# A change to a kernel

A Trainium2 kernel in Tile. Each change is traced through the code before it is run; then its result is given, and at the end why.

## The inputs

From the reference program:

~~~python
D_MODEL = 1024
BATCH = 1
SEQ = 512
DEPTH = 1
DEC_BATCH = 1
DEC_SEQ = 2048
PAST_LEN = 128
HEAD_DIM = 64
DIFF_HEADS = D_MODEL // (4 * HEAD_DIM)
DIFF_VDIM = 2 * HEAD_DIM
DIFF_WIDTH = DIFF_HEADS * DIFF_VDIM
SWA_HEADS = D_MODEL // (2 * HEAD_DIM)
SWA_KV_HEADS = SWA_HEADS // 4
SWA_GROUP = SWA_HEADS // SWA_KV_HEADS
SWA_WIDTH = SWA_HEADS * HEAD_DIM
MIX_WIDTH = DIFF_WIDTH + SWA_WIDTH
WINDOW = 128
BLOCK = 128
QBLOCK = 128
N_EXPERTS = 16
EXPERT_FF = 1024
CAPACITY_FACTOR = 2
ROPE_THETA = 10000.0
EPS = 1e-6
W_DQ = DIFF_HEADS * 2 * HEAD_DIM
W_DK = DIFF_HEADS * 2 * HEAD_DIM
W_DV = DIFF_WIDTH
W_SQ = SWA_HEADS * HEAD_DIM
W_SK = SWA_KV_HEADS * HEAD_DIM
W_SV = SWA_KV_HEADS * HEAD_DIM
IN_WIDTH = W_DQ + W_DK + W_DV + W_SQ + W_SK + W_SV
kernel_name = "hymba_diff_band_gqa_expert_choice_encoder"
_drawn_inputs = setup_inputs
def setup_inputs(seed: int = 0) -> dict:
    key = jax.random.key(seed)
    ks = jax.random.split(key, 24)
    f32 = jnp.float32
    nrm = lambda k, shape, s: jax.random.normal(k, shape, f32) * s
    gain = lambda k, shape: 1.0 + 0.05 * jax.random.normal(k, shape, f32)
    return {
        "x_prompt": nrm(ks[0], (BATCH, SEQ, D_MODEL), 1.0),
        "x_sample": nrm(ks[1], (DEC_BATCH, DEC_SEQ, D_MODEL), 1.0),
        "attn_norm": gain(ks[2], (DEPTH, D_MODEL)),
        "w_in": nrm(ks[3], (DEPTH, D_MODEL, IN_WIDTH), D_MODEL ** -0.5),
        "diff_q_norm": gain(ks[4], (DEPTH, HEAD_DIM)),
        "diff_k_norm": gain(ks[5], (DEPTH, HEAD_DIM)),
        "lambda_q1": nrm(ks[6], (DEPTH, HEAD_DIM), 0.1),
        "lambda_k1": nrm(ks[7], (DEPTH, HEAD_DIM), 0.1),
        "lambda_q2": nrm(ks[8], (DEPTH, HEAD_DIM), 0.1),
        "lambda_k2": nrm(ks[9], (DEPTH, HEAD_DIM), 0.1),
        "diff_subln": gain(ks[10], (DEPTH, DIFF_VDIM)),
        "swa_q_norm": gain(ks[11], (DEPTH, HEAD_DIM)),
        "swa_k_norm": gain(ks[12], (DEPTH, HEAD_DIM)),
        "swa_sink": nrm(ks[13], (DEPTH, SWA_HEADS), 0.5),
        "w_out": nrm(ks[14], (DEPTH, MIX_WIDTH, D_MODEL), MIX_WIDTH ** -0.5),
        "ffn_norm": gain(ks[15], (DEPTH, D_MODEL)),
        "w_router": nrm(ks[16], (DEPTH, D_MODEL, N_EXPERTS), D_MODEL ** -0.5),
        "w_gate": nrm(ks[17], (DEPTH, N_EXPERTS, D_MODEL, EXPERT_FF), D_MODEL ** -0.5),
        "w_up": nrm(ks[18], (DEPTH, N_EXPERTS, D_MODEL, EXPERT_FF), D_MODEL ** -0.5),
        "w_down": nrm(ks[19], (DEPTH, N_EXPERTS, EXPERT_FF, D_MODEL), EXPERT_FF ** -0.5),
    }
def setup_inputs(seed=0):
    import zlib
    import numpy as np
    out = dict(_drawn_inputs(seed))
    spreads = {}
    factors = {'lambda_q1': 87.24,
     'lambda_k2': 100.924,
     'swa_q_norm': 6.672,
     'swa_k_norm': 8.0,
     'swa_sink': 8.0,
     'lambda_k1': 3.313}
    for name, (base, spread) in spreads.items():
        noise = np.random.default_rng([zlib.crc32(name.encode()), seed]).standard_normal(out[name].shape)
        drawn = base * np.exp(spread * noise) if base else spread * noise
        out[name] = __import__('jax').numpy.asarray(drawn.astype(out[name].dtype))
    for name, factor in factors.items():
        out[name] = (out[name] * factor).astype(out[name].dtype)
    return out
~~~

## The kernel

This version passes the check below. Parts that the changes do not touch are left out, as marked.

~~~python
import math
from contextlib import ExitStack
import concourse.bass as bass
import concourse.tile as tile
from concourse import mybir
from concourse.masks import make_identity
F32 = mybir.dt.float32
F32R = mybir.dt.float32r
BF = mybir.dt.bfloat16
I32 = mybir.dt.int32
AF = mybir.ActivationFunctionType
OP = mybir.AluOpType
# ... lines 13 to 19 left out
NS, NP = 16, 4
NB = NS + NP
T = NB * P
HEADS = 4
# ... lines 24 to 31 left out
class Plan:
# ... lines 33 to 60 left out
    def run(s):
        n = len(s.ops)
        after = [[] for _ in range(n)]
        left = [len(o[4]) for o in s.ops]
        for i, o in enumerate(s.ops):
# ... lines 66 to 72 left out
        for _ in range(n):
# ... lines 74 to 80 left out
            t, _, i, e = best
# ... lines 82 to 92 left out
def hybrid_encoder_kernel(tc, a, out_s, out_p):
# ... lines 94 to 102 left out
    with ctx:
# ... lines 104 to 107 left out
        q_d = dram.tile([HEADS, 2, P, T], F32, name="q_d")
        k_d = dram.tile([HEADS, 2, P, T], F32, name="k_d")
# ... lines 110 to 113 left out
        n2p_d = dram.tile([NP * P, D], F32, name="n2p_d")
        rstd_all = keep.tile([P, NB], F32, name="rstd_all")
        epsx_all = keep.tile([P, NB], F32, name="epsx_all")
# ... lines 117 to 146 left out
        with ExitStack() as st:
# ... lines 148 to 241 left out
            def split_pairs(pk, q, n):
                for h in range(n):
                    nc.tensor.transpose(pk[:, h, :], q[:, h * P:(h + 1) * P], ident)
                hl = wk.tile([P, HEADS, 2, P], F32R, name="hl")
# ... lines 246 to 248 left out
            def store_pairs(dst, q, b):
                pk = ps1.tile([P, HEADS, P], F32, name="pk", tag="pk")
                hl = split_pairs(pk, q, HEADS)
# ... lines 252 to 353 left out
            def consts_1():
# ... lines 355 to 362 left out
                for i, n in enumerate(("q1", "k1", "q2", "k2")):
# ... lines 364 to 376 left out
            SQ, SV, SM, RK, RQ, M8, PS, PT, PO, BO = ({} for _ in range(10))
            for b in range(3, NB):
                end = b == NB - 1
# ... lines 380 to 399 left out
                nxt = (b + 1) % NB
# ... lines 401 to 410 left out
                if b + 2 < NB:
# ... lines 412 to 415 left out
                xr[(b + 2) % NB] = load_xr((b + 2) % NB)
                if b == NB - 3:
                    raws = [load_w(a["w_in"][3], h) for h in range(2)]
                if b == NB - 2:
# ... lines 420 to 430 left out
            sq2 = w1[:, 2 * KD * 256 + n:].rearrange("p (h r t) -> p h r t", h=HEADS, r=2)
# ... lines 432 to 436 left out
            proj(z0, X[0], wv, 512, lambda k: store_pairs(q_d, R[NB - 1, 0][0], NB - 1) if k == 7 else None)
            for k in range(KD):
                split_k(wkv, kv_raw[:, k, :], k)
            rope_b(R[NB - 1, 1])
# ... lines 441 to 455 left out
            def store_k2(b):
                pk = ps1.tile([P, HEADS, P], F32, name="pk", tag="pk")
# ... lines 458 to 469 left out
            def store_qi(b, i):
                half = [slice(r * HD, (r + 1) * HD) for r in range(2)]
                if i == 0:
                    pk = PS[b] = ps1.tile([P, HEADS, P], F32, name="pk", tag="pk")
                    for p in range(HEADS):
                        nc.tensor.transpose(pk[:, p, :], RQ[b][0][:, p * P:(p + 1) * P], ident)
                elif i == 1:
                    SQ[b] = sq2 if b % 2 else smp.tile([P, HEADS, 2, P], F32R, name="sqs", bufs=1)
# ... lines 478 to 484 left out
            def window(b):
                first, last = (0, NS - 1) if b < NS else (NS, NB - 1)
# ... lines 487 to 557 left out
            def band_o(b, g, i):
                po = PO[b, g].rearrange("p c i t -> p (c i) t")
                if i == 0:
                    o = BO[b, g] = wk.tile([P, 4, P], F32, name="bo", tag="vv" if b < NB - 1 else "t2")
# ... lines 562 to 590 left out
            def at(dt, f, *args):
                events.append((clock[0] + dt, len(events), f, args))
# ... lines 593 to 619 left out
            def band_ops(b, h):
# ... lines 621 to 638 left out
                if h % 4 == 3:
                    ops += [(40, e, d, [po], [o], r, band_o, g, i) for i, (e, d, r) in enumerate(
                        (("act", 0.55, ("vv" if b < NB - 1 else "t2", 2, o)), ("dve", 0.6, None), ("pool", 1.1, None)))]
                return ops
            def band(b):
                for h in range(8):
                    for dt, _, _, _, _, _, f, *args in band_ops(b, h):
                        at(5 * h + dt, f, b, *args)
            def drain():
                left = {(f, args) for _, _, f, args in events if f is not None}
                ops = [(40 * b + 5 * h + op[0], b, h, op) for b in range(NB - 3, NB) for h in range(8) for op in band_ops(b, h)]
                pl = Plan()
                for i, (e, d) in enumerate((("pe", 0.45), ("act", 1.0), ("dve", 1.1))):
                    pl.op(0, e, d, store_qi, NB - 1, i, w=[("q", NB - 1)])
                for _, b, h, (_, e, d, r, w, ring, f, *args) in sorted(ops, key=lambda op: op[0]):
                    if b > NB - 3 or (f, (b, *args)) in left:
# ... lines 655 to 660 left out
            store_pairs(k_d, R[NB - 1, 1][0], NB - 1)
# ... lines 662 to 665 left out
            for b in range(1, NB):
                if b + 2 < NB:
                    xr[b + 2] = load_xr(b + 2)
                if b + 1 < NB:
# ... lines 670 to 682 left out
        with ExitStack() as st:
# ... lines 684 to 707 left out
            def load_prompt(h):
                t = pp.tile([P, 6, NP * P], F32R, name="ph")
# ... lines 710 to 714 left out
                v = pp.tile([P, NP, P], F32, name="pv")
# ... lines 716 to 718 left out
            class Unit:
                small = False
                def __init__(u, n, h, i):
                    u.n, u.h, u.i, u.nb = n, h, i, NP if u.small else NS
# ... lines 723 to 818 left out
                def plan_out(u, op, v, p):
# ... lines 820 to 824 left out
                    for i, (e, d) in enumerate((("dve", 0.27), ("act", 0.3), ("dve", 0.13), ("pool", 0.5), ("dve", 0.27))):
                        op("f", e, d, u.fin, i, r=[o] if i == 0 else [], w=[f])
                    late = u.h == HEADS - 1 and u.i >= u.nb - 4
                    op("f", "pool" if late else "sp", 1.1 if late else 0.1, u.store, late, r=[f], w=[("st", u.n)])
            class Prompt(Unit):
                small = True
                def q(u):
                    u.S = pss.tile([P, 2, 512], F32, name="s", bufs=1)
                    for c in range(2):
                        u.qk(u.S[:, c], c, 0)
                def m(u):
                    u.mx = wk.tile([P, 2], F32, name="pmx")
                    nc.vector.tensor_reduce(u.mx, u.S, axis=AX, op=OP.max)
                    nc.vector.tensor_scalar(u.mx, u.mx, -SCALE, None, op0=OP.mult)
                def keys(u, c, hl, k0):
                    return prompts[u.h][0][:, c, hl]
                def values(u, kb):
                    return prompts[u.h][2][:, kb, :]
                def exp(u):
                    u.pr = [pp.tile([P, NP * P], F32, name=f"p{c}") for c in range(2)]
                    u.r = wk.tile([P, 2], F32, name="cr")
                    for c in range(2):
                        nc.scalar.activation(u.pr[c], u.S[:, c], AF.Exp, bias=u.mx[:, c:c + 1], scale=SCALE,
                                             accum_out=u.r[:, c:c + 1])
                def start(u):
                    u.q()
                    u.m()
                    at(2, u.exp)
                    at(3, u.ratio)
                    for i in range(2):
                        at(3, u.combine_p, i)
                    at(11, u.t, 0)
                    at(11, u.tc, 0)
                    at(12, u.pv, 0)
                    for i, dt in enumerate((12, 12, 14, 14, 16)):
                        at(dt, u.fin, i)
                    at(16, u.store, False)
# ... lines 862 to 874 left out
            def load_mx(b):
                tok = slice(b * P, (b + 1) * P)
                mix = mxp.tile([P, 512], F32, name="mix")
                nc.sync.dma_start(mix, do_d[tok, :])
                mixT = mxp.tile([P, 4, P], F32, name="mixT")
                nc.sync.dma_start(mixT, so_d[:, tok].rearrange("(k p) t -> p k t", p=P))
                return mix, mixT
# ... lines 882 to 887 left out
            def first_mx():
                MX[0], MX[1] = load_mx(0), load_mx(1)
                load_res(0)
            def first_t():
                MT[0] = mt_tiles()
                first["t"] = ps1.tile([P, 4, P], F32, name="cpt")
                for k in range(4):
                    nc.tensor.transpose(first["t"][:, k, :], MX[0][0][:, k * P:(k + 1) * P], ident)
            def first_split(i):
                src = first["t"] if i < 2 else MX[0][1]
# ... lines 898 to 908 left out
            H, N2, NT_, MT, MX, RT, first = ({} for _ in range(7))
# ... lines 910 to 918 left out
            stream = [(h, i) for h in range(HEADS) for i in range(NS // 4)]
# ... lines 920 to 924 left out
            late = NS * (HEADS - 1)
            for h in range(HEADS):
                for i in range(NS):
                    if h * NS + i == late + NS - 3:
                        pl.op(-1, "load", 2, first_mx, w=["mx"], r=[("st", late + j) for j in range(4)])
                        pl.op(late + NS - 4, "pe", 0.44, first_t, r=["mx"], w=["mt"], ring=("t", 1, "mt"))
                        for j, (e, d) in enumerate((("act", 0.5), ("dve", 0.6), ("act", 0.6), ("pool", 1.25))):
# ... lines 932 to 935 left out
                    if i == 3 and h + 1 < HEADS:
# ... lines 937 to 953 left out
        affp = keep.tile([P, NP, E], F32, name="affp")
        slots = keep.tile([P, NS, E], F32, name="slots")
        slotp = keep.tile([P, NP, E], F32, name="slotp")
        auxs = keep.tile([P, NS, E, 5], BF, name="auxs")
        auxp = keep.tile([P, NP, E, 5], BF, name="auxp")
# ... lines 959 to 964 left out
        affpT = tk.tile([P, NP * P], F32, name="affpT")
# ... lines 966 to 1043 left out
        for e in range(E):
            one = [((e, f), a["w_gu"][e, f]) for f in range(FC)]
            one += [((e, FC + q), a["w_dn"][e, q // 2, q % 2]) for q in range(4)]
            if e == 1:
                both = zip(one[:FC], chunks[:FC])
# ... lines 1049 to 1058 left out
        def w_split(part=None):
# ... lines 1060 to 1082 left out
        def onehot_p(x):
            x.ohp = wkE.tile([P, NP, 2 * CP], BF, name="ohp", bufs=1)
            for b in range(NP):
                nc.vector.tensor_scalar(x.ohp[:, b, :], iota_p, slotp[:, b, x.e:x.e + 1], None, op0=OP.is_equal)
        def pick(x, g0, g1):
# ... lines 1088 to 1094 left out
            for gi in range(g0, g1):
                nb = NS if gi < 2 else NP
# ... lines 1097 to 1128 left out
        with ExitStack() as st:
# ... lines 1130 to 1140 left out
                hi, lo = mt_tiles()
                pt = ps.tile([P, 4, P], F32, name="cpt")
                for k in range(4):
                    nc.tensor.transpose(pt[:, k, :], mx[0][:, k * P:(k + 1) * P], ident)
                split_w(hi[:, :4], lo[:, :4], pt)
                nc.scalar.activation(hi[:, 4:], mx[1], AF.Copy)
                nc.gpsimd.tensor_sub(lo[:, 4:], mx[1], hi[:, 4:].bitcast(F32))
                return hi, lo
            def slow(b):
                return NS <= b < NB - 1
            def split_n(b):
                src = N2[b]
                pt = ps.tile([P, KD, P], F32, name="dpt")
                for k in range(KD):
                    nc.tensor.transpose(pt[:, k, :], src[:, k * P:(k + 1) * P], ident)
                hi = wk.tile([P, KD, P], F32R, name="nth", bufs=1)
                lo = wk.tile([P, KD, P], F32R, name="ntl", bufs=1)
                split_w(hi, lo, pt)
                NT_[b] = hi, lo
            def where(b):
                return (out_s, n2s_d, b, affs) if b < NS else (out_p, n2p_d, b - NS, affp)
            def outproj(b, c):
                mh, ml = MT[b]
                cs = slice(c * 512, (c + 1) * 512)
                o = ps.tile([P, 512], F32, name="do", bufs=2)
                for k in range(KD):
                    mm3(o, mh[:, k, :], ml[:, k, :], wo[c][:, 0, k], wo[c][:, 1, k], k == 0, k == KD - 1)
                    tick(1)
                h = H[b]
                nc.vector.tensor_add(h[:, cs], o, h[:, cs])
            def norm2(b):
                out, n2d, r, aff = where(b)
                h = H[b]
                nc.sync.dma_start(out[r * P:(r + 1) * P, :], h)
                s = wk.tile([P, 3], F32, name="dst")
                n2 = tk.tile([P, D], F32, name="n2")
                nc.scalar.activation(n2, h, AF.Square, accum_out=s[:, 0:1])
                nc.vector.tensor_scalar(s[:, 1:2], s[:, 0:1], 1.0 / D, EPS, op0=OP.mult, op1=OP.add)
                pow_mhalf(s[:, 2:3], s[:, 1:2], 1)
                if slow(b):
                    nc.scalar.activation(n2, h, AF.Copy, scale=s[:, 2:3])
                    nc.gpsimd.tensor_mul(n2, n2, ffn_g)
                else:
                    nc.vector.scalar_tensor_tensor(n2, h, s[:, 2:3], ffn_g, op0=OP.mult, op1=OP.mult)
                nc.sync.dma_start(n2d[r * P:(r + 1) * P, :], n2)
                N2[b] = n2
            def router(b, pr=None):
                nh, nl = NT_[b]
                pr = small_ps() if pr is None else pr
                for j, n in enumerate((nh, nl)):
                    for k in range(KD):
                        nc.tensor.matmul(pr[:2 * E, :P], wrh[:, k].rearrange("p s e -> p (s e)"), n[:, k, :],
                                         start=(j == 0 and k == 0), stop=(j == 1 and k == KD - 1))
                lt = tk.tile([2 * E, P], F32, name="lt")
                nc.scalar.activation(lt, pr[:2 * E, :P], AF.Copy)
                RT[b] = pr, lt
            def router_2(b):
                out, n2d, r, aff = where(b)
                pr, lt = RT.pop(b)
                nc.tensor.transpose(pr[:, P:P + 2 * E], lt, ident[:2 * E, :2 * E])
                lg = tk.tile([P, E], F32, name="lg", bufs=2)
                sm = tk.tile([P, 4], F32, name="dsm", bufs=2)
                nc.vector.tensor_copy(lg, pr[:, P + E:P + 2 * E])
                nc.vector.tensor_add(lg, lg, pr[:, P:P + E])
                nc.vector.tensor_reduce(sm[:, 0:1], lg, axis=AX, op=OP.max)
                nc.vector.tensor_scalar(sm[:, 1:2], sm[:, 0:1], -1.0, None, op0=OP.mult)
                nc.scalar.activation(lg, lg, AF.Exp, bias=sm[:, 1:2], accum_out=sm[:, 2:3])
                nc.vector.reciprocal(sm[:, 3:4], sm[:, 2:3])
                nc.vector.tensor_scalar(aff[:, r, :], lg, sm[:, 3:4], None, op0=OP.mult)
                many = RT[b] = tk.tile([P, nj, E], F32, name="many", bufs=1)
                nc.vector.tensor_scalar(many, lg[:, None, :].to_broadcast([P, nj, E]), sm[:, 3:4], None, op0=OP.mult)
            def router_3(b, pt=None):
                out, n2d, r, aff = where(b)
                pt = small_ps() if pt is None else pt
                nc.tensor.transpose(pt[:Q, :P], RT.pop(b).rearrange("p j e -> p (j e)"), ident)
                nc.scalar.activation((affsT if b < NS else affpT)[:Q, r * P:(r + 1) * P], pt[:Q, :P], AF.Copy)
            bcast_row(ffn_g, a["ffn_norm"], D)
            nc.sync.dma_start(wrr, a["w_router"].rearrange("(k p) e -> p k e", p=P))
            for h in range(2):
                for k in range(4):
# ... lines 1221 to 1227 stand in the diff
                    try:
                        next(gens[0])
                    except StopIteration:
                        gens.pop(0)
# ... lines 1232 to 1248 stand in the diff
                    if slow(b - 1):
                        at(12, split_n, b - 1)
                    t = 15 if slow(b - 1) else 13
                    at(t, router, b - 1)
                    at(t + 2, router_2, b - 1)
                    if b < NS:
                        at(t + 7, router_3, b - 1)
                    if b == NS:
                        gens.append(first_sample(X[0]))
                        parts = gate_parts(affs, auxs, NS, "s")
                        at(17, router_3, b - 1)
                        at(17, slot)
                if b > NS:
                    at(1, router_3, b - 2) if b > NS + 1 else None
                    for t in SLOTS[b - NS - 1]:
                        at(t, slot)
                    at(9, next, parts, None)
                    at(14, next, parts, None)
# ... lines 1267 to 1275 stand in the diff
                    outproj(b, 0)
                if b >= 1 and not slow(b - 1):
                    split_n(b - 1)
                tick(1)
                if b + 1 < NB:
                    MT[b + 1] = split_m(MX[b + 1])
                tick(1)
                outproj(b, 1)
                norm2(b)
                if b == 1:
                    w_load()
                    w_load()
            while gens:
                slot()
        stay.close()
        pst = pool(ctx, "psT", 1, PSUM)
        def cnt_ps():
            return pst.tile([P, 512], F32, name="cnt")
        with ExitStack() as st:
            wk = wkE = pool(st, "wkE", 2)
            xp = pool(st, "xE", 2)
            ps = pool(st, "psE", 2, PSUM)
            def new_x(x):
                x.xh = xp.tile([P, KD, NT], F32R, name="xeh")
                x.xl = xp.tile([P, KD, NT], F32R, name="xel")
            def first_turn(x, q):
                if q < 4:
                    pt = ps.tile([P, 2, 2 * P], F32, name="pt0", tag=f"gu{q % 2}")
                    ks, ts = slice(2 * q, 2 * q + 2), slice(0, 2 * P)
                else:
                    pt = ps.tile([P, 4, P], F32, name="pt0", tag="dn")
                    ks, ts = slice(4 * q - 16, 4 * q - 12), slice(2 * P, NT)
                for i, k in enumerate(range(ks.start, ks.stop)):
                    for gi, (t0, n) in enumerate(groups):
                        if ts.start <= t0 < ts.stop:
                            t0 -= ts.start
                            nc.tensor.transpose(pt[:, i, t0:t0 + n], x.xes[gi][:, k * P:(k + 1) * P], ident)
                if q >= 4:
                    if q == 4:
                        x.xp = xp.tile([P, KD, 2 * CP], F32R, name="xp", bufs=1)
                        x.hp = xp.tile([P, KD, 2 * CP], F32R, name="hp", bufs=1)
                    split_w(x.xp[:, ks, :CP], x.xp[:, ks, CP:], pt[:, :, :CP])
                else:
                    split_w(x.xh[:, ks, ts], x.xl[:, ks, ts], pt)
            def turn(x, k):
                if k == 0:
                    new_x(x)
                pt = ps.tile([P, 512], F32, name="pt", bufs=1)
                for gi, (t0, n) in enumerate(groups):
                    nc.tensor.transpose(pt[:, t0:t0 + n], x.xes[gi][:, k * P:(k + 1) * P], ident)
                nc.scalar.activation(x.xh[:, k, :], pt[:, :NT], AF.Copy)
                nc.vector.tensor_sub(x.xl[:, k, :], pt[:, :NT], x.xh[:, k, :].bitcast(F32))
            def gate_up(x, f, n, mid, step):
                wh, wl = split.pop((x.e, f))
                wh = wh.rearrange("p (s k f) -> p s k f", s=2, f=P)
                wl = wl.rearrange("p (s k f) -> p s k f", s=2, f=P)
                pg = []
                for s in range(2):
                    p = ps.tile([P, 512], F32, name=f"gu{s}")
                    for k in range(KD):
                        mm3(p[:, :n], wh[:, s, k, :], wl[:, s, k, :], x.xh[:, k, :n], x.xl[:, k, :n], k == 0, k == KD - 1)
                        step()
                    pg.append(p)
                    if s == 0:
                        mid()
                hr = wk.tile([P, NT], F32, name="hr")
                nc.scalar.activation(hr[:, :n], pg[0][:, :n], AF.Silu)
                nc.vector.tensor_mul(hr[:, :n], hr[:, :n], pg[1][:, :n])
                nc.scalar.activation(x.hh[:, f, :n], hr[:, :n], AF.Copy)
                nc.vector.tensor_sub(x.hl[:, f, :], hr[:, :2 * P], x.hh[:, f, :2 * P].bitcast(F32))
                if n == NT:
                    nc.vector.tensor_sub(x.hh[:, f, NT:], hr[:, 2 * P:], x.hh[:, f, 2 * P:NT].bitcast(F32))
            def gate_up_p(x, f):
                wh, wl = (w.rearrange("p (s k f) -> p k s f", s=2, f=P) for w in split.pop((x.e, f)))
                p = ps.tile([P, 512], F32, name="dn")[:, :2 * P]
                for k in range(KD):
                    nc.tensor.matmul(p, x.xp[:, k], wh[:, k], start=(k == 0), stop=False)
                    nc.tensor.matmul(p, x.xp[:, k], wl[:, k], start=False, stop=(k == KD - 1))
                x.g = wk.tile([P, 2 * P], F32, name="gup", bufs=1)
                nc.scalar.activation(x.g, p, AF.Copy)
# ... lines 1356 to 1364 left out
            def down_p(x, half):
# ... lines 1366 to 1368 left out
                for q in range(2):
                    wh, wl = split.pop((x.e, FC + 2 * half + q))
                    for f in range(4):
                        fs = slice(f * 512, (f + 1) * 512)
                        for i, w in enumerate((wh, wl)):
                            nc.tensor.matmul(p, x.hp[:, 4 * q + f], w[:, fs], start=(q == f == i == 0), stop=(q == 1 and f == 3 and i == 1))
                    w_split()
                    w_load()
                nc.vector.tensor_scalar(x.yp[:, half * 512:(half + 1) * 512], p, x.gate[:, 2:3], None, op0=OP.mult)
            def down(x, half, ngr=3, step=lambda: None):
                ws = [split.pop((x.e, FC + 2 * half + q)) for q in range(2)]
                if half == 0:
                    x.ys = [wk.tile([P, D], F32, name=f"y{gi}", bufs=1) for gi in range(ngr)]
                for gi in range(ngr):
                    p = ps.tile([P, 512], F32, name="dn")
                    for f in range(KD):
                        wh, wl = ws[f // 4]
                        fs = slice((f % 4) * 512, (f % 4 + 1) * 512)
                        if gi < 2:
                            ts = slice(gi * P, (gi + 1) * P)
                            mm3(p, x.hh[:, f, ts], x.hl[:, f, ts], wh[:, fs], wl[:, fs], f == 0, f == KD - 1)
                        else:
                            hs = x.hh[:, f, 2 * P:]
                            nc.tensor.matmul(p, hs, wh[:, fs], start=(f == 0), stop=False)
                            nc.tensor.matmul(p, hs, wl[:, fs], start=False, stop=(f == KD - 1))
                        step()
                    if gi != 1 or ngr == 2:
                        w_split()
                        w_load()
                    nc.vector.tensor_scalar(x.ys[gi][:, half * 512:(half + 1) * 512], p, x.gate[:, gi:gi + 1], None, op0=OP.mult)
            def scatter(idx, y, out):
                nc.gpsimd.indirect_dma_start(out=out, out_offset=bass.IndirectOffsetOnAxis(ap=idx, axis=0),
                                             in_=y, in_offset=None, compute_op=OP.add)
            def scatter_s(x):
                for gi in range(2):
                    scatter(x.idx[:, gi:gi + 1], x.ys[gi], out_s)
            def scatter_p(x, y):
                for hf in range(2):
                    scatter(x.idx[:CP, 2:3], y[hf * CP:(hf + 1) * CP, :], out_p)
            def last_block(x, y):
                b = NB - 1
                hi, lo = (xp.tile([P, KD, NT], F32R, name=n)[:, :, :P] for n in ("xeh", "xel"))
                for g in range(2):
                    pt = ps.tile([P, 4, P], F32, name="pt0", tag="dn")
                    for k in range(4):
                        nc.tensor.transpose(pt[:, k, :], N2[b][:, (4 * g + k) * P:(4 * g + k + 1) * P], ident)
                    split_w(hi[:, 4 * g:4 * g + 4], lo[:, 4 * g:4 * g + 4], pt)
                NT_[b] = hi, lo
                router_3(b - 1, ps.tile([P, 512], F32, name="pt", bufs=1))
                yield
                router(b, ps.tile([P, 512], F32, name="pt", bufs=1))
                yield
                router_2(b)
                for _ in gate_parts(affp, auxp, NP, "p"):
                    pass
                router_3(b, ps.tile([P, 512], F32, name="pt", bufs=1))
                yield
                yield from choose(affp, affpT, slotp, NP, CP, "p")
                onehot_p(x)
                onehot_s(y)
                yield
                pick(x, 2, 3)
                onehot_p(y)
                yield
                pick(y, 0, 2)
                yield
                yield
                first_turn(x, 4)
                first_turn(x, 5)
                yield
                pick(y, 2, 3)
                yield
                yield
                yield
                for k in range(KD):
                    turn(y, k)
                    yield
            def new_h(x):
                x.hh = xp.tile([P, KD, NT + CP], F32R, name="hh", bufs=1)
                x.hl = xp.tile([P, KD, 2 * P], F32R, name="hl", bufs=1)
            x, y = X[:2]
# ... lines 1450 to 1456 stand in the diff
            w_load()
            w_load()
            new_h(x)
            for f in range(FC):
                for t in (4, 12):
                    at(t, next, lb, None)
                for i in range(4):
                    at(2 + 4 * i, w_split, i)
                at(15, w_load)
                gate_up(x, f, 2 * P, lambda: None, lambda: tick(1))
            for half in range(2):
                for t in range(2, 33, 5):
                    at(t, next, lb, None)
                down(x, half, 2, lambda: tick(2))
            for _ in lb:
                pass
            scatter_s(x)
            for e in range(1, E):
                x = X[e]
                y = X[e + 1] if e + 1 < E else None
                new_h(x)
                for f in range(FC):
                    def mid():
                        if y is not None and f >= 4:
                            turn(y, 2 * (f - 4))
                        w_split()
                        w_load()
                        if y is not None and f == 0:
                            onehot_s(y)
                            onehot_p(y)
                        if y is not None and f == 2:
                            pick(y, 0, 3)
                    gate_up(x, f, NT, mid, lambda: None)
                    if e == 1:
                        if f:
                            gate_up_p2(X[0], f - 1)
                        gate_up_p(X[0], f)
                    if y is not None and f >= 4:
                        turn(y, 2 * (f - 4) + 1)
                    if e == 1:
                        w_split()
                        w_load()
                for half in range(2):
                    down(x, half)
                    if e == 1:
                        if half == 0:
                            gate_up_p2(X[0], FC - 1)
                        down_p(X[0], half)
                scatter_s(x)
                scatter_p(x, x.ys[2])
                if e == 1:
                    scatter_p(X[0], X[0].yp)
_OUTS = [((NP * P, D), "float32"), ((NS * P, D), "float32")]
def _layout(inputs):
    import numpy as np
    v = {k: np.asarray(x) for k, x in inputs.items()}
    x = np.ascontiguousarray(np.concatenate([v["x_sample"][0], v["x_prompt"][0]], axis=0))
    w_in = v["w_in"][0]
    a = {"x": x}
    a["xT"] = x.reshape(NB, P, KD, P).transpose(0, 3, 2, 1)
    a["w_in"] = w_in[:, :2048].reshape(KD, P, 4, 512).transpose(2, 1, 0, 3)
    a["w_in_kv"] = w_in[:, 2048:].reshape(KD, P, 256).transpose(1, 0, 2)
    for n in ("attn_norm", "diff_q_norm", "diff_k_norm", "lambda_q1", "lambda_k1", "lambda_q2", "lambda_k2",
              "diff_subln", "swa_q_norm", "swa_k_norm", "swa_sink", "w_out", "ffn_norm", "w_router"):
        a[n] = v[n][0]
    a["attn_norm"] = a["attn_norm"].reshape(KD, P).T
    gu = np.stack([v["w_gate"][0], v["w_up"][0]], axis=0)
    a["w_gu"] = gu.reshape(2, E, KD, P, FF // P, P).transpose(1, 4, 3, 0, 2, 5).reshape(E, FF // P, P, 2048)
    a["w_dn"] = v["w_down"][0].reshape(E, 2, 4, P, 2, 512).transpose(0, 4, 1, 3, 2, 5).reshape(E, 2, 2, P, 2048)
    inv = (np.float32(1.0) / (10000.0 ** (np.arange(0, HD, 2) / HD)).astype(np.float32)).astype(np.float32)
    ang = np.arange(NS * P, dtype=np.float32)[:, None] * inv[None, :]
    ang = np.concatenate([ang, ang], axis=-1).astype(np.float64)
    sgn = np.where(np.arange(HD) < HD // 2, -1.0, 1.0)
    cs = np.stack([np.cos(ang), np.sin(ang) * sgn]).astype(np.float32)
    a["cos_sin"] = cs.reshape(2, NS, P, HD).transpose(2, 0, 1, 3)
    return {k: np.ascontiguousarray(x) for k, x in a.items()}
def kernel(**inputs):
    import numpy as np
    import concourse.bacc as bacc
    from concourse.bass_utils import run_bass_kernel_spmd
# ... lines 1537 to 1540 left out
    outs = [nc.dram_tensor(f"out_{i}_dram", s, mybir.dt.from_np(np.dtype(d)), kind="ExternalOutput").ap()
            for i, (s, d) in enumerate(_OUTS)]
# ... lines 1543 to 1547 left out
~~~

## The check

Each version is built for the chip and then run in the instruction-level simulator with its race detector on. The run must end, and the outputs must be finite and agree with the reference within bounds. A version can fail by a data race, a semaphore race, a deadlock, NaN or inf, wrong values, a read of memory that it has not written, or a refusal by the build. The simulator fills memory that was never written with NaN and refuses most reads of bytes that still belong to an earlier tile. Tile gives a tile its slot at its first write; tiles of one tag take their slots in the order in which the code first writes them, while other ready work may be reordered; a deadlock over slots is found when the kernel is built.

## Change 1, to the kernel above

~~~diff
--- before.py
+++ after.py
@@ -1221,7 +1221,7 @@
                     split_wo_h(1, h, k)
                     split_wo_l(1, h, k, nc.vector)
             split_w(wrh[:, :, 0, :], wrh[:, :, 1, :], wrr)
-            SLOTS = (2, 7, 12, 17), (4, 9, 14), (1, 6, 11, 14, 16, 17)
+            SLOTS = (4, 9, 14), (2, 7, 12), (1, 5, 10, 15, 17)
             gens = []
             def slot():
                 if gens:
@@ -1232,17 +1232,27 @@
             for h in range(2):
                 load_prompt(h)
             at(40, choose_consts)
+            def start_prompt(h, i):
+                Prompt(0, h, i).start()
+            def late_mx(b):
+                MX[b] = load_mx(b)
             for b in range(NB):
-                if b + 2 < NB:
-                    MX[b + 2] = load_mx(b + 2)
+                if b + 2 < NB - 2:
+                    late_mx(b + 2)
                 if b + 1 < NB:
                     load_res(b + 1)
                 if b == 0:
-                    for j in range(HEADS * NP):
-                        at(14 + 18 * j, lambda j=j: Prompt(0, j // NP, j % NP).start())
-                    for h in range(2, HEADS):
-                        at(72 * h - 50, load_prompt, h)
-                if b == NS + 1:
+                    units = [(h, i) for h in range(HEADS) for i in range(NP if h < 2 else 2)]
+                    for j, (h, i) in enumerate(units):
+                        t = 14 + 21 * j
+                        at(t + 3 if t % 18 in (1, 2, 3) else t, start_prompt, h, i)
+                    for h, t in ((2, 98), (3, 182)):
+                        at(t, load_prompt, h)
+                    for (h, i), t in zip(((2, 2), (3, 2), (2, 3), (3, 3)), (276, 283, 292, 301)):
+                        at(t, start_prompt, h, i)
+                    at(301, late_mx, NB - 2)
+                    at(319, late_mx, NB - 1)
+                if b == NS + 2:
                     rest.close()
                     wsp = pool(ctx, "wsE", 3, side="right")
                 if b >= 1:
@@ -1267,9 +1277,9 @@
                 if b == 2:
                     at(3, places, auxs, NS)
                     at(9, places, auxp, NP)
-                if NS < b < NB - 1:
-                    for i in range(4):
-                        at(1 + 4 * i, w_split, i)
+                if b == NS + 2:
+                    for i in range(8):
+                        at(1 + 2 * i, w_split, i % 4)
                 if b == 0:
                     tick(8)
                 else:
@@ -1450,7 +1460,8 @@
             fold = wk.tile([P, CP], F32, name="fold", bufs=1)
             nc.vector.tensor_add(fold, ident[:, :CP], ident[:, CP:])
             lb = last_block(x, y)
-            next(lb)
+            for _ in range(3):
+                next(lb)
             new_x(x)
             for q in range(4):
                 first_turn(x, q)
~~~

### Trace

1. Hunks in order.
 - `SLOTS`: three tick lists become 3, 3 and 5 entries; they advance `gens`.
 - Prompt schedule: `start_prompt` and `late_mx` replace the lambda; starts, `load_prompt` times and the loads of `MX[18]` and `MX[19]` move. Touched: `do_d`, the `mix`/`mixT` tags, the `ph`/`pv` tags and PSUM tag `s`.
 - `rest.close()` and the pool `wsE` move from b = 17 to b = 18.
 - `w_split` parts: formerly four in each of b = 17 and 18, now eight in b = 18.
 - Tail: `next(lb)` once becomes three times before `new_x(x)`. Touched: tags `xeh`, `xel`, `pt`, `dn`.

2. Clock. `outproj` calls `tick(1)` for each of the KD = 8 k values. A trip b >= 1 has 8 + 1 + 1 + 8 = 18 ticks; b = 0 has `tick(8)` plus 10, also 18. Relative to the b = 0 entry, trip b starts at 18b: b=14 at 252, b=15 at 270, b=16 at 288, b=17 at 306, b=18 at 324, b=19 at 342.

3. Unit starts. `units` holds (0,0..3), (1,0..3), (2,0..1), (3,0..1), twelve in all. 14 + 21j gives 14, 35, 56, 77, 98, 119, 140, 161, 182, 203, 224, 245. The residues mod 18 are 14, 17, 2, 5, 8, 11, 14, 17, 2, 5, 8, 11, so 56 becomes 59 and 182 becomes 185. The other four are 276 (2,2), 283 (3,2), 292 (2,3), 301 (3,3). All sixteen (h, i) pairs appear once. A unit stores at +16.

4. Is `do_d` read before a prompt unit stores its block? The main loop now runs `late_mx(b + 2)` only for b + 2 < 18, that is blocks 2 to 17.
 - Block 16 (i=0) is loaded at 252; its last unit (3,0) starts at 224 and stores at 240.
 - Block 17 (i=1) is loaded at 270; (3,1) starts at 245 and stores at 261.
 - Block 18 (i=2) is loaded at 301; (2,2) stores at 292, (3,2) at 299.
 - Block 19 (i=3) is loaded at 319; (2,3) stores at 308, (3,3) at 317.
 Each load is issued in program order after the stores, and `do_d` passes through Tile's dependency tracking, which adds the DMA completion wait. The Trainium skill page on DMA says queue placement alone would not order them; the tracked semaphore does.

5. Is any `MX` entry missing when used? `MT[b + 1] = split_m(MX[b + 1])` in b=17 comes after 9 ticks, at 315, and needs `MX[18]`, set at 301. In b=18 it is at 333 and needs `MX[19]`, set at 319. `MX[17]`, used in b=16 at 297, was set at 270. Loads still occur in block order and later than before, so no more `mix` tiles are live at once.

6. Does `load_prompt` overwrite K/V still in use? Heads 0 and 1 are loaded up front. Head 2 loads at 98; the last head-0 unit starts at 77 and its `pv` is at 89. Head 3 loads at 182; the last head-1 unit starts at 161 and has `pv` at 173. First uses are 185 for head 2 and 224 for head 3. The late units of heads 2 and 3 still use `prompts[2]` and `prompts[3]`, and nothing is loaded after head 3. Two slots suffice.

7. The last four units overlap: 276, 283, 292 and 301 with a length of 16. Can they lock slots? Tag `s` has bufs=1: a unit writes S at +0 and reads it last at +2 (`exp`), while the closest follower starts at +7. `pmx` and `cr` are created at +0 and +2 in `wk`, with state on each object. `p0`/`p1` may be read until +11 while the follower's `exp` is at +9. If only one buffer exists, the follower waits for transposes of the earlier unit. Those transposes need nothing from the follower, as every stage of the earlier unit is traced before the same stage of the next. That gives a delay, not a cycle. The bodies of `t`, `pv` and `fin` are left out.

8. Small PSUM interplay with the router. In b=16, `router` is at 301, `router_2` at 303; unit (2,3) has `t` at 303 and `pv` at 304. Events carry `(time, len(events))`; `router_2` is pushed at 288, and the unit's stages at 292. Heap or list ordering by the second field is not fully visible, but either order of `router_2` and `t` at 303 keeps the data dependences: `router_2`'s transpose into the `pr` tile needs `lt` and `ident`, and the unit's `t` needs its own probabilities. Unit (3,3) transposes at 312, and `router(16)` is at 321.

9. Do any prompt events remain when `rest.close()` runs? The last unit event is the store at 317 and the last `late_mx` is at 319; the close is at 324. The old version had a last unit at 284 + 16 = 300 against a close at 306, so the margin for units grows from 6 to 7 ticks.

10. Is `wsp` used before it exists? The `w_split` events fall at 324 + 1, 3, ..., 15, after the pool is made at the top of the trip. Parts are `i % 4` = 0,1,2,3,0,1,2,3: two whole tiles, as before, matching the two `w_load()` calls at b == 1. Eight parts end at 339, inside b=18. The tail's later `w_load()` pair sees the same counts. `wsE` takes the room of `rest` at the later trip; the amount is unchanged.

11. `SLOTS`. With the slot at b=16 tick 17, new slots are b17: 4, 9, 14; b18: 2, 7, 12; b19: 1, 5, 10, 15, 17. Old: b17: 2, 7, 12, 17; b18: 4, 9, 14; b19: 1, 6, 11, 14, 16, 17. The n-th new slot is never earlier (5th: b17@17 to b18@2; 8th: b18@14 to b19@1; 12th: b19@14 to b19@17). So `parts`, advanced at 9 and 14, is never behind compared with before. `while gens: slot()` finishes the rest inside the same `with`. The body of `first_sample` is left out; slots 2 to 4 now run while `rest` is still open, a space question the printed lines do not settle.

12. Tail. Next 1 transposes `N2[19]`, splits it and runs `router_3(18)`: `RT[18]` comes from `router_2` at 342 + 17, before the trip ends at 360. Next 2 runs `router(19)`. Next 3 runs `router_2`, `gate_parts(affp, ...)` and `router_3(19)`. Tag `pt` has one buffer; the three tiles are used strictly in sequence, `pr` being last read by `router_2` before the third tile. `xeh`/`xel` order stays: hi/lo, x, y. With two buffers, y reuses hi/lo, last read by `router(19)`. `first_turn(x, 0..3)` needs `x.xes[0..1]`, finished by the gens drain. Later `lb` steps shift two earlier, while `for _ in lb` still exhausts it before e = 1 uses `x.xp` and `X[1]`. `new_h(x)` tags are not touched by `lb`.
 Could `turn(y, 0)` meet x's live tiles? It takes the third allocation, so the hi/lo slot, leaving x intact.

13. Weighing: the riskiest new access is `load_mx(19)` against the store of unit (3,3). It is closed by `at(319, late_mx, NB - 1)` coming after 301 + 16 = 317 and before use at 333. The pool close at 324 also lies after every event. Remaining doubt is space and hidden PSUM sharing. The forecast is that the version passes.

Verdict before the run: it passes the check (chance of passing: 83 in 100).

### Result

The version passed the check. It also gave the right result on a Trainium2 chip.

## Why change 1 passed

A near version produced NaN or inf:

~~~text
NonfiniteError: do_d_68 has 16384 nan elements, 25%
~~~

From that version to this one:

~~~diff
--- before.py
+++ after.py
@@ -1245,7 +1245,7 @@
                     units = [(h, i) for h in range(HEADS) for i in range(NP if h < 2 else 2)]
                     for j, (h, i) in enumerate(units):
-                        t = 14 + 22 * j
+                        t = 14 + 21 * j
                         at(t + 3 if t % 18 in (1, 2, 3) else t, start_prompt, h, i)
-                    for h, t in ((2, 100), (3, 188)):
+                    for h, t in ((2, 98), (3, 182)):
                         at(t, load_prompt, h)
                     for (h, i), t in zip(((2, 2), (3, 2), (2, 3), (3, 3)), (276, 283, 292, 301)):
~~~

The easiest place to break is the order in which `load_mx` reads `do_d` and the prompt units store to it. Tile can order a load only after stores traced before it.

The loop's `late_mx(b + 2)` reads block 17 at the top of b = 15, tick 270. Its last unit is (3, 1), j = 11. With `t = 14 + 21 * j` it starts at 245 and stores at 261.

In the near version, `14 + 22 * j` gives 256. 256 % 18 is 4, so no 3 is added. The store falls at 272, two ticks after the load, and head 3's columns are read unwritten. That is 128 × 128 = 16384 of 128 × 512 elements, exactly the message's 25%. Unit (3, 0) still stored in time there, 250 against 252, so one quarter of one block is what fails.

Blocks 18 and 19 hold through `at(301, late_mx, NB - 2)` and `at(319, late_mx, NB - 1)`, after stores at 299 and 317. Their uses come at 315 and 333. The deciding rule, that a read must be traced after the write it needs, comes from the code and the message. `rest.close()` at 324 follows every unit event.

The trace in hindsight. The forecast was right. Step 4 decided it: it counted the stores against all four loads, and its block 17 pair (261 against 270) is the pair the near version broke. Step 13 named block 19 as the riskiest; its margin of 2 ticks, like block 18's, is indeed the smallest.

Step 6's "Two slots suffice" and step 7's "That gives a delay, not a cycle" rested on left-out pool sizes and stage bodies. In step 7 the follower's `exp` at +9 is traced before the earlier unit's `t` at +11, so its stage-by-stage argument alone does not close a one-buffer case.

The result settles those doubts, step 11's space question with `rest` open longer, and step 8's unseen event ordering for this version.

To carry over. When producers and loads of a DRAM tile are placed by tick numbers, compute for every block the last producer's store tick, with any adjustment such as `t % 18`, and require it before the load's tick, including loads left in the main loop.
